# A change to a kernel

A Trainium2 kernel in raw Bass. Each change is traced through the code before it is run; then its result is given, and at the end why.

## The inputs

From the reference program:

~~~python
D_MODEL = 1024
BATCH = 1
SEQ = 256
DEPTH = 2
HEAD_DIM = 64
HGRN_WIDTH = D_MODEL // 4
HGRN_HEADS = HGRN_WIDTH // HEAD_DIM
HGRN_KEY_DIM = HEAD_DIM
HGRN_VAL_DIM = HEAD_DIM
HGRN_KEY_WIDTH = HGRN_HEADS * HGRN_KEY_DIM
HGRN_CHUNK = 64
ATTN_WIDTH = 3 * D_MODEL // 8
ATTN_HEADS = ATTN_WIDTH // HEAD_DIM
DILATED_PAIRS = ((128, 1), (512, 4), (2048, 16))
ATTN_BLOCK = 128
NUM_BUCKETS = 32
MAX_DISTANCE = 2048
SSM_WIDTH = D_MODEL - HGRN_WIDTH - ATTN_WIDTH
SSM_HEADS = SSM_WIDTH // HEAD_DIM
SSM_GROUPS = 2
SSM_STATE = 128
SSM_CONV = 4
SSM_CHUNK = 64
SSM_CONV_CH = SSM_WIDTH + 2 * SSM_GROUPS * SSM_STATE
MIX_WIDTH = HGRN_WIDTH + ATTN_WIDTH + SSM_WIDTH
IN_SIZES = (HGRN_KEY_WIDTH, HGRN_KEY_WIDTH, HGRN_WIDTH, HGRN_WIDTH, ATTN_WIDTH, ATTN_WIDTH, ATTN_WIDTH, SSM_WIDTH, SSM_CONV_CH, SSM_HEADS)
IN_COLS = 2 * HGRN_KEY_WIDTH + 2 * HGRN_WIDTH + 3 * ATTN_WIDTH + SSM_WIDTH + SSM_CONV_CH + SSM_HEADS
PEER_HEADS = 8
PEER_NKEYS = 128
PEER_DKEY = 128
def setup_inputs(seed=0):
    out = dict(first_inputs(seed))
    for name, value in second_inputs(seed + 1).items():
        if name != "x":
            out[name + "_2"] = value
    return out
def setup_inputs(seed=0):
    import zlib
    import numpy as np
    out = dict(_drawn_inputs(seed))
    spreads = {}
    factors = {'hgrn_norm_w': 5.056,
     'q_norm_w': 8.0,
     'k_norm_w': 8.0,
     'rel_bias': 2.783,
     'ssm_d': 4.402,
     'ffn_norm_w': 8.0,
     'ret_gn_2': 8.0,
     'sg_ln_2': 8.0,
     'norm_xa_2': 8.0,
     'norm_mem_2': 8.0,
     'norm_ffn_2': 3.745,
     'final_norm_2': 2.852}
    for name, (base, spread) in spreads.items():
        noise = np.random.default_rng([zlib.crc32(name.encode()), seed]).standard_normal(out[name].shape)
        drawn = base * np.exp(spread * noise) if base else spread * noise
        out[name] = jnp.asarray(drawn.astype(out[name].dtype))
    for name, factor in factors.items():
        out[name] = (out[name] * factor).astype(out[name].dtype)
    return out
~~~

## The kernel

This version passes the check below. Parts that the changes do not touch are left out, as marked.

~~~python
from collections import defaultdict
from contextlib import ExitStack, contextmanager
import numpy as np
import concourse.bass as bass
from concourse import mybir
ALU = mybir.AluOpType
ACT = mybir.ActivationFunctionType
AX = mybir.AxisListType
F32 = mybir.dt.float32
F32R = mybir.dt.float32r
U32 = mybir.dt.uint32
F16 = mybir.dt.float16
I32 = mybir.dt.int32
P = 128
T = 256
D = 1024
TT = T // P
KD = D // P
DEPTH = 2
# ... lines 20 to 31 left out
NKEYS, TOPK, PEER_HEADS = 128, 16, 8
# ... lines 33 to 37 left out
BLOCKS = NKEYS // 2
GROUP = 8
GROUPS_OF_TOKENS = T // GROUP
GATE_BANKS = (0, 1, 2, 3)
GATE_SCALE = 2.0 ** 14
FEW = GROUP // 2
SUMS = T // FEW
STAGES = 4
GATES = T * NKEYS // 2
HELD = BLOCKS // 2
# ... lines 48 to 50 left out
LEAD = HELD // 2 - 2
GATE_SPLIT = [LEAD, LEAD + 1]
QUARTER = [5 + s for s in range(SUMS)]
LATE_BY = [sum(QUARTER[2 * n + 1] <= 4 * i + 4 for n in range(GROUPS_OF_TOKENS)) for i in range(HELD - LEAD)]
LATE_BY[-1] = GROUPS_OF_TOKENS
LEAD_SPLIT = [1, 2, 3, 5, 6, 8, 9, 10, 12, 13]
LEAD_LOADS = [2, 0, 1, 3, 5, 4, 6, 7, 8, 9, 10, 12, 11, 13, *GATE_SPLIT]
LEAD_PLACE = {0: (1, 0), 1: (0, 1), 2: (0, 0), 3: (1, 1)}
for _n, _b in enumerate(LEAD_LOADS[4:]):
    LEAD_PLACE[_b] = LEAD_PLACE[_n]
# ... lines 61 to 66 stand in the diff
HELD_SLOTS = 4
BACK = {15 + 2 * k: k for k in range(8)}
IN2 = 3 * 256 + 2 * 256 + 2 * 512 + 512 + 3 * D
RET_HEADS, RET_V = 4, 128
# ... lines 71 to 79 left out
FRONT = [(j, n) for j, block in enumerate(HYBRID_BLOCKS[:8]) for n in range(2 if block[4] == 256 else 4)] + MIX_ORDER
QUERY_ORDER = [(10, 0), (10, 1), (11, 0), (11, 1), (10, 2), (10, 3), (11, 2), (11, 3)]
FRONT += QUERY_ORDER
FRONT_SLOTS = 6
EARLY, LATE = range(4), range(4, CONV_TILES)
HI_SLOTS, RAW_SLOTS, CHUNK_SIZE = 4, 8, 1024
# ... lines 86 to 138 left out
COLUMNS = {"w_in": IN1, "w_out": D, "peer_w_query": D, "w_in_2": IN2, "w_a_out_2": D, "w_b_out_2": D, "w_c_out_2": D,
# ... lines 140 to 158 left out
    def __init__(self, before=None):
        self.known = before
        self.marks, self.per, self.turns, self.semaphores = {}, {}, {}, {}
class Program:
# ... lines 163 to 165 left out
    def count(self, name=None, stream=None):
        counted = stream or self.own_name
        self.counts[counted] += 1
        if name:
            name = self.named(name)
            assert name not in self.steps.marks, name
            self.steps.marks[name] = (counted, [(loop, base[counted]) for loop, _, base in self.path],
                                      self.counts[counted])
        return self.steps.semaphores[counted], 16 if stream else 1
# ... lines 175 to 221 left out
    def at(self, name, back=0):
        if self.steps.known is None:
            return self.steps.semaphores["dma_start"], 1
        marks = self.steps.known.marks
        if self.named(name) in marks:
            return self.value(*marks[self.named(name)], back)
        last = [f"{name}@hybrid{DEPTH - 1}"]
        return self.value(*marks[next(k for k in (name, *last) if k in marks)], back)
# ... lines 230 to 257 left out
        at = 2 * (T + P) + REL + n * P
# ... lines 259 to 262 left out
        at = h * (T + P)
# ... lines 264 to 266 left out
    at = 4 * (T + P)
# ... lines 268 to 273 left out
def build(nc, dram, out, steps):
    ctx = ExitStack()
    with ctx:
        def sb(name, shape, dt=F32):
            return ctx.enter_context(nc.sbuf_tensor(name, shape, dt))
# ... lines 279 to 282 left out
        with nc.sbuf_tensor("h_t", [P, KD, T], F32) as HT:
            pass
        HT_LO = sb("h_t_lo", [P, KD, T], F32R)
        with nc.sbuf_tensor("ring_lo", [P, RAW_SLOTS, CHUNK_SIZE], F32R) as RAW_LO:
            pass
# ... lines 288 to 295 stand in the diff
        HPAR = sb("hybrid_params", [P, N_HYBRID])
        LB = sb("lower", [P, 16])
        STAT = sb("stat", [P, 128])
# ... lines 299 to 305 stand in the diff
        with ExitStack() as second:
            second.enter_context(nc.sbuf_tensor("before_ya", [P, 3 * 512], F32))
            YA_HI = second.enter_context(nc.sbuf_tensor("ya_hi", [P, 2, T], F32R))
        GELU = sb("gelu", [P, 2, 512])
        COEF_HI, COEF_LO = sb("coef_hi", [P, 2, 512], F32R), sb("coef_lo", [P, 2, 512], F32R)
        KEYS = sb("keys", [P, P])
        with nc.sbuf_tensor("out_lo", [P, OUT_SLOTS, D], F32R) as OUT_LO:
            pass
        with nc.sbuf_tensor("hot_second1", [P, GROUP, 2, P], F16) as HOT2_ODD:
            pass
        sb("odd_room", [P, 2 * GROUP * P])
        with nc.sbuf_tensor("hk_first", [P, T, 2], F16) as HK_FIRST, nc.sbuf_tensor("hk_second", [P, T, 2], F16) as HK_SECOND, \
                nc.sbuf_tensor("gate_parts", [P, 2, T, 2], F16) as PARTS:
            pass
        sb("parts_room", [P, 4 * T])
        HOT2 = (HOT2_EVEN, HOT2_ODD)
        with nc.sbuf_tensor("arena", [P, 32768 + STAGES * GROUP * 64], F32) as ARENA:
            pass
        with ExitStack() as second:
            def over(name, shape, dt=F32R):
                return second.enter_context(nc.sbuf_tensor(name, shape, dt))
# ... lines 327 to 330 left out
            W_HI = over("w_hi", [P, HI_SLOTS, CHUNK_SIZE])
# ... lines 332 to 335 left out
        with nc.sbuf_tensor("held_lo", [P, HELD, 512], F32R) as HELD_LO:
            pass
        with nc.sbuf_tensor("before_gate_hi", [P, 17 * 512], F32), nc.sbuf_tensor("gate_hi0", [P, D], F32R) as GATE_HI0, \
                nc.sbuf_tensor("lead_x_hi", [P, KD, T], F32R) as LEAD_X_HI, nc.sbuf_tensor("lead_x_lo", [P, KD, T], F32R) as LEAD_X_LO, \
                nc.sbuf_tensor("first_hi", [P, 2, D], F32R) as FIRST_HI:
            pass
        DOWN_HI, DOWN_LO = sb("down_hi", [P, 2, 2 * D], F32R), sb("down_lo", [P, 2, 2 * D], F32R)
        UP_HI, UP_LO = sb("up_hi", [P, 2, 2 * D], F32R), sb("up_lo", [P, 2, 2 * D], F32R)
        with nc.sbuf_tensor("held_hi", [P, HELD_SLOTS, 512], F32R) as HELD_HI:
            pass
        with nc.sbuf_tensor("gate_hi1", [P, D], F32R) as GATE_HI1, nc.sbuf_tensor("gate_hi2", [P, D], F32R) as GATE_HI2:
# ... lines 347 to 408 left out
        packed, at = [], 0
# ... lines 410 to 465 left out
        def front_hi(j, n):
            slot = FRONT.index((j, n)) % FRONT_SLOTS
            k, w = front_shape(j)
            return (OUT_LO, OUT_HI)[slot // 3][:, slot % 3, 0:k * w].rearrange("p (k w) -> p k w", w=w)
        def split_block(sp, l, j, n):
# ... lines 471 to 474 left out
            k, cols, slot = front_shape(j)[0], COLUMNS[name], 4 * (j % 2) + n
            ap = bass.AP(tensor=dram[name].tensor, offset=l * (D * cols) + k * n * P * cols + c0,
                         ap=[[cols, P], [P * cols, k], [1, w]])
            sp.e.dma_start(front_raw(j, n, RAW), ap).then_inc(*sp.count(f"h{j}c{n}_in", f"dma_w{slot}"))
        def front_high(a, *chunks):
            for j, n in chunks:
# ... lines 481 to 484 left out
                a.e.activation(front_hi(j, n), front_raw(j, n, RAW), ACT.Copy).then_inc(*a.count(f"h{j}c{n}_hi"))
        def front_low(v, *chunks):
            for j, n in chunks:
                v.e.wait_ge(*v.at(f"h{j}c{n}_hi"))
                v.e.tensor_tensor(front_raw(j, n, RAW_LO), front_raw(j, n, RAW), front_hi(j, n).bitcast(F32), ALU.subtract) \
                    .then_inc(*v.count(f"h{j}c{n}_lo"))
        def front_chunk(pe, j, n, tag, x, free=()):
# ... lines 492 to 496 left out
            hi, lo = front_hi(j, n), front_raw(j, n, RAW_LO)
            last = KD // k - 1
            if j in (0, 4, 5, 10, 11):
                for c in range(-(-w // P)):
                    cw = min(P, w - c * P)
                    for kc in range(k):
                        for i, (y, z) in enumerate(((hi, x[0]), (hi, x[1]), (lo, x[0]))):
                            m = pe.e.matmul(PS[0:cw, 2 * (j % 2) + c // 2, (c % 2) * T:(c % 2 + 1) * T],
                                            y[:, kc, c * P:c * P + cw], z[:, k * n + kc, :],
                                            start=n == 0 and c % 2 == 0 and kc == 0 and i == 0,
                                            stop=n == last and kc == k - 1 and i == 2, skip_group_check=True)
            else:
                for t in range(TT):
                    o = slice(t * P, (t + 1) * P)
                    for kc in range(k):
                        for i, (z, y) in enumerate(((x[0], hi), (x[0], lo), (x[1], hi))):
                            m = pe.e.matmul(PS[:, 2 * (j % 2) + t, 0:w], z[:, k * n + kc, o], y[:, kc, :],
                                            start=n == 0 and kc == 0 and i == 0, stop=n == last and kc == k - 1 and i == 2)
# ... lines 515 to 521 stand in the diff
                return (GATE_HI0, GATE_HI1, GATE_HI2)[(2 * (b - LEAD) + j) % 3][:, :]
# ... lines 523 to 528 stand in the diff
                n = 2 * (b - LEAD) + j - 3
                return f"act_half{LEAD + n // 2}{n % 2}" if n >= 0 else "h11_mm"
            n = 2 * LEAD_SPLIT.index(b) + j - LEAD_SLOTS
            return f"act_half{LEAD_SPLIT[n // 2]}{n % 2}" if n >= 0 else "h11_mm"
        def lead_raw(b, j, of):
            slot, part = LEAD_PLACE[b]
            return of[:, 4 * slot + 2 * part + j, :]
        def lead_high(a, b, js=(0, 1)):
            a.e.wait_ge(*a.at(f"down_in{b}"))
            for j in js:
                a.e.wait_ge(*a.at(lead_slot_free(b, j)))
                a.e.activation(lead_slot(b, j), lead_raw(b, j, RAW), ACT.Copy).then_inc(*a.count(f"lead_hi{b}{j}"))
        def lead_low(e, b, j):
            e.e.wait_ge(*e.at(f"lead_hi{b}{j}"))
            e.e.tensor_tensor(lead_raw(b, j, RAW_LO), lead_raw(b, j, RAW), lead_slot(b, j).bitcast(F32), ALU.subtract) \
                .then_inc(*e.count(f"lead_lo{b}{j}"))
        def lead_lows(p, sort):
            p.e.wait_ge(*p.at(sort))
            for b, j in LOWS[sort]:
                lead_low(p, b, j)
        def place_taken(b):
            users = [i for i in LOADS[:LOADS.index(b)] if LEAD_PLACE[i] == LEAD_PLACE[b]]
            slot, part = LEAD_PLACE[b]
            return f"act_mm{users[-1]}" if users else f"h{10 + slot}c{2 * part + 1}_mm"
        def held_block(sp, b, l):
            slot, part = LEAD_PLACE[b]
            ap = bass.AP(tensor=dram["peer_down"].tensor, offset=l * (NKEYS * NKEYS * D) + b * (2 * P * D),
                         ap=[[D, P], [P * D, 2], [1, D]])
            view = RING[:, slot, 2 * D * part:2 * D * (part + 1)].rearrange("p (j n) -> p j n", j=2)
            sp.e.dma_start(view, ap).then_inc(*sp.count(f"down_in{b}", f"dma_{'up' if part else 'down'}{slot}"))
        def peer_block(sp, which, b, slot, l, name=None):
            n = 2 * D
            if which == "down":
                ap = bass.AP(tensor=dram["peer_down"].tensor, offset=l * (NKEYS * NKEYS * D) + b * (2 * P * D),
                             ap=[[D, P], [P * D, 2], [1, D]])
                view = RING[:, slot, 0:n].rearrange("p (j n) -> p j n", j=2)
            else:
                ap = bass.AP(tensor=dram["peer_up"].tensor, offset=l * (NKEYS * NKEYS * D) + b * (2 * D),
# ... lines 567 to 572 stand in the diff
            early, late = s * FEW * 64, late_stage(s // 2) + s % 2 * FEW * 64
            whole = ARENA[:, early:early + 1]
            return bass.AP(tensor=whole.tensor, offset=whole.offset,
                           ap=[whole.ap[0], [late - early, 2], [64, FEW], [1, 64]])
        def gate_sums(s):
            return PS[:, GATE_BANKS[s % len(GATE_BANKS)], :].rearrange("p (k h n) -> p h k n", k=FEW, h=2)
        def raw(which, slot):
            return RING[:, slot, 0:2 * D] if which == "down" else RING[:, slot, 2 * D:4 * D]
        def act_bank(b):
            return 4 + b % 2
# ... lines 583 to 589 stand in the diff
        def held_slot(b):
            return HELD_HI[:, b % HELD_SLOTS, :]
        def up_raw(b, j):
            return RING[:, b % 2, (2 + j) * D:(3 + j) * D]
# ... lines 594 to 603 left out
        def enter_scaled(v, s, weight, t, half):
            v.e.wait_ge(*v.at(f"t{t}{half}@in{s}"))
            w = weight[:, 4 * half:4 * half + 4].unsqueeze(2).broadcast_to([P, 4, P])
            v.e.tensor_tensor(HT[:, 4 * half:4 * half + 4, t * P:(t + 1) * P],
                              PS[:, 4 + 2 * t + half, :].rearrange("p (k n) -> p k n", k=4), w, ALU.mult) \
                .then_inc(*v.count(f"m{t}{half}@in{s}"))
        def enter_high(a, s, half):
            for t in range(TT):
                o = (slice(None), slice(4 * half, 4 * half + 4), slice(t * P, (t + 1) * P))
                a.e.wait_ge(*a.at(f"m{t}{half}@in{s}"))
                a.e.activation(HT_HI[o], HT[o], ACT.Copy).then_inc(*a.count(f"h{t}{half}@in{s}"))
        def enter_low(v, s, t, half):
            o = (slice(None), slice(4 * half, 4 * half + 4), slice(t * P, (t + 1) * P))
            v.e.wait_ge(*v.at(f"h{t}{half}@in{s}"))
            v.e.tensor_tensor(HT_LO[o], HT[o], HT_HI[o].bitcast(F32), ALU.subtract).then_inc(*v.count(f"l{t}{half}@in{s}"))
# ... lines 619 to 677 left out
        def hybrid_params(p, l):
            p.e.dma_start(HPAR[:, :], bass.AP(tensor=dram["hybrid_par"].tensor, offset=l * (P * N_HYBRID),
                                              ap=[[N_HYBRID, P], [1, N_HYBRID]])) \
                .then_inc(*p.count(None, "dma_params"))
            p.e.dma_start(KEYS[:, :], bass.AP(tensor=dram["sub_keys"].tensor, offset=l * (P * P),
                                              ap=[[P, P], [1, P]])).then_inc(*p.count(f"params@in{l}", "dma_params"))
        def hybrid_pool(p):
            for l in p.layers("hybrid", DEPTH):
# ... lines 686 to 688 left out
                if l == 0:
                    p.e.wait_ge(*p.at("bias_out"))
                    p.e.dma_start(HANK, bass.AP(tensor=bias_rows.tensor, offset=0,
# ... lines 692 to 702 left out
                    p.e.wait_ge(*p.at("bias_ready"))
                    p.e.dma_start(bias_full, BIAS).then_inc(*p.count("bias_kept", "dma_bias_out"))
                p.e.wait_ge(*p.at("key_mm11"))
                p.e.wait_ge(*p.mine())
# ... lines 707 to 712 stand in the diff
                    p.e.dma_start(KEYS[:, 0:KD], bass.AP(tensor=dram["second_par"].tensor, offset=SECOND_PARAMS["norm_mix"][0],
                                                         ap=[[N_SECOND, P], [1, KD]])) \
                        .then_inc(*p.count(f"params@in{DEPTH}", "dma_params"))
        def hybrid_scalar(a, l):
# ... lines 717 to 719 left out
            if l == 0:
                a.e.wait_ge(*a.at("bias_mm@in0"))
                a.e.activation(ONE[0:AT_HEADS, 0:REL], PS[0:AT_HEADS, 3, 0:REL], ACT.Copy).then_inc(*a.count("bias_sb@in0"))
# ... lines 723 to 790 left out
            for s in (0, 64):
                a.e.activation(grams[s:s + 32, :, :, s + 32:s + 64],
                               PS[s:s + 32, 6:8, :].rearrange("p i (n t) -> p i n t", t=P)[:, :, :, s + 32:s + 64],
                               ACT.Copy).then_inc(*a.count("merge32" if s else None))
# ... lines 795 to 809 left out
            a.e.activation(HEADS, PS[:, 4, :], ACT.Copy).then_inc(*a.count())
# ... lines 811 to 841 left out
            for n in range(5):
                a.e.wait_ge(*a.at(f"pt{n}"))
                w = min(4, 18 - 4 * n) * P
                a.e.activation(PT.rearrange("p h k t -> p (h k t)")[:, n * 512:n * 512 + w], PS[:, PROB_BANKS[n], 0:w],
                               ACT.Copy).then_inc(*a.count(f"pt{n}_ev"))
# ... lines 847 to 877 left out
            a.e.activation(LEAD_X_HI[:, :, :], HT[:, :, :], ACT.Copy).then_inc(*a.count("lead_ht_hi"))
            lead_high(a, 0)
            for t in range(TT):
                for group in range(2):
                    a.e.wait_ge(*a.at(f"key_mm{t}{group}"))
                    for c in range(2):
                        to = SC[:, t, :, :].rearrange("p (h c) n -> p h c n", c=2)[:, 4 * group:4 * group + 4, c, :]
                        a.e.activation(to, PS[:, 4 - 4 * t + 2 * c + group, :].rearrange("p (h n) -> p h n", h=4), ACT.Copy) \
                            .then_inc(*a.count(f"key_ev{t}" if c and group else None))
                if t == 0:
                    lead_high(a, LEAD_SPLIT[0])
            def act_out(b):
                a.e.wait_ge(*a.at(f"act_mm{b}"))
                a.e.activation(act_of(b), PS[:, act_bank(b), :], ACT.Gelu_apprx_tanh).then_inc(*a.count(f"act_ev{b}"))
            lead_high(a, LEAD_SPLIT[1])
# ... lines 893 to 898 stand in the diff
                    lead_high(a, LEAD + 1, (0,))
                act_out(b)
                if b == LEAD - 3:
                    a.e.wait_ge(*a.at("best_off"))
                    a.e.activation(BESTV, OFF, ACT.Exp).then_inc(*a.count("best_exp"))
            def gates_out(s):
                if s // 2 >= STAGES and s % 2 == 0:
                    a.e.wait_ge(*a.at(f"late_out{s // 2 - STAGES}"))
                a.e.wait_ge(*a.at(f"sum{s}"))
                a.e.activation(gates_of(s), gate_sums(s), ACT.Copy, scale=1.0 / GATE_SCALE).then_inc(*a.count(f"gates{s}"))
            def acts_out(s):
# ... lines 910 to 933 stand in the diff
                    a.e.wait_ge(*a.at(out_slot_free(b, j)))
                a.e.activation(OUT_HI[:, out_slot(b, j), :], up_raw(b, j), ACT.Copy).then_inc(*a.count(f"up_hi{b}{j}"))
            def held_high(b):
                up_high(b, 0)
                if b < STAGES:
                    a.e.wait_ge(*a.at(f"late_out{GROUPS_OF_TOKENS - STAGES + b}"))
# ... lines 940 to 942 left out
                a.e.activation(held_slot(b), act_of(b), ACT.Copy).then_inc(*a.count(f"held_hi{b}"))
                up_high(b, 1)
            held_high(0)
            for b in range(LEAD, HELD):
                if 4 * (b - LEAD) + 3 > QUARTER[SUMS - 2]:
                    act_out(b)
# ... lines 949 to 956 stand in the diff
                    a.e.wait_ge(*a.at(f"down_in{HELD + slot}"))
                    high("down", slot, f"down_hi_first{slot}")
            a.e.wait_ge(*a.at("up_first0"))
            a.e.wait_ge(*a.at(f"out_mm{HELD - 5}1"))
            high("up", 0, "up_hi_first")
            def gelu(b, name):
                a.e.activation(GELU[:, b, :], PS[:, 4 + b, :], ACT.Gelu_apprx_tanh).then_inc(*a.count(name))
            def coef_high(b, name):
                a.e.activation(COEF_HI[:, b, :], GELU[:, b, :], ACT.Copy).then_inc(*a.count(name))
            a.e.wait_ge(*a.at("act_in_first"))
            with a.loop("peer", BLOCKS // 4 - 1):
# ... lines 968 to 977 left out
                high("up", 1, "up_hi1")
# ... lines 979 to 1003 left out
        def hybrid_tensor(pe, l):
# ... lines 1005 to 1219 left out
            def act_quarter(b, q):
# ... lines 1221 to 1224 left out
                for kc in range(4 * first, 4 * first + 4):
                    m = pe.e.matmul(PS[:, act_bank(b), j * T:(j + 1) * T],
                                    lead_raw(b, j, RAW)[:, kc * P:(kc + 1) * P], HT[:, kc, :],
                                    start=kc == 0, stop=kc == KD - 1)
                if q == 3:
                    m.then_inc(*pe.count(f"act_mm{b}"))
            def passes_quarter(b, q):
                j, first = divmod(q, 2)
                if q == 0:
                    pe.e.wait_ge(*pe.at("key_ev0" if b < 2 else f"act_ev{b - 2}"))
                if first == 0:
                    pe.e.wait_ge(*pe.at(f"lead_lo{b}{j}"))
# ... lines 1237 to 1243 stand in the diff
                    m.then_inc(*pe.count(f"act_half{b}{j}"))
# ... lines 1245 to 1251 stand in the diff
            for b in range(LEAD):
                if b == 0:
                    pe.e.wait_ge(*pe.at("lead_ht_lo"))
                for q in range(4):
# ... lines 1256 to 1263 left out
            for n in range(4 * (HELD - LEAD)):
                act_part(LEAD + n // 4, n % 4)
                for s in range(SUMS):
                    if QUARTER[s] == n:
                        sums(s)
            for b in range(HELD):
                for j in range(2):
                    pe.e.wait_ge(*pe.at(f"held_lo{b}"))
                    pe.e.wait_ge(*pe.at(f"up_lo{b}{j}"))
                    for t in range(TT):
                        o = slice(j * T + t * P, j * T + (t + 1) * P)
                        hi, lo = held_slot(b)[:, o], HELD_LO[:, b, o]
                        for half in range(2):
                            c = slice(half * 512, (half + 1) * 512)
                            w_hi, w_lo = OUT_HI[:, out_slot(b, j), c], OUT_LO[:, out_slot(b, j), c]
# ... lines 1279 to 1312 left out
            pe.e.wait_ge(*pe.at("ht_lo"))
# ... lines 1314 to 1345 left out
        def lower_bounds(v):
# ... lines 1347 to 1355 left out
            v.e.tensor_tensor(LB[:, 10:12], LB[:, 6:8], LB[:, 6:8], ALU.subtract).then_inc(*v.count())
            v.e.tensor_tensor(LB[:, 12:14], LB[:, 6:8], LB[:, 8:10], ALU.add).then_inc(*v.count())
            v.e.wait_ge(*v.mine())
            v.e.tensor_tensor(LB[:, 12:14], LB[:, 12:14], LB[:, 6:8], ALU.subtract).then_inc(*v.count())
            v.e.wait_ge(*v.at("bias_mm@in0"))
        def hybrid_vector(v, l):
# ... lines 1362 to 1685 left out
            v.e.tensor_tensor(HT[:, :, :], HT[:, :, :], ROOT.unsqueeze(1).broadcast_to([P, KD, T]), ALU.mult).then_inc(*v.count("ht"))
# ... lines 1687 to 1700 left out
            def hot(n):
                at = n * GROUP
                pairs = NUMBERS[:, :].rearrange("p (a b) -> p a b", b=2).unsqueeze(1).broadcast_to([P, GROUP, P // 2, 2])
                def each(ap):
                    return ap.unsqueeze(2).broadcast_to([P, GROUP, P // 2, 2])
                def paired(ap):
                    return ap.rearrange("p j (a b) -> p j a b", b=2)
                v.e.tensor_tensor(paired(MASK[:, n % 2, :, :]), pairs, each(HK_SECOND[:, at:at + GROUP, :]), ALU.is_equal) \
# ... lines 1709 to 1711 left out
                v.e.tensor_tensor(paired(HOT1[:, n % 2, :, :]), pairs, each(HK_FIRST[:, at:at + GROUP, :]), ALU.is_equal) \
                    .then_inc(*v.count())
                v.e.wait_ge(*v.at(f"mask{n}"))
                for part in range(2):
                    v.e.tensor_tensor(paired(HOT2[n % 2][:, :, part, :]), paired(MASK[:, n % 2, :, :]),
                                      each(PARTS[:, part, at:at + GROUP, :]), ALU.mult) \
# ... lines 1718 to 1722 left out
                    .then_inc(*v.count(f"fold{n}"))
                for k in range(1, w):
                    v.mark(f"fold{n + k}")
            for n in range(GROUPS_OF_TOKENS):
# ... lines 1727 to 1736 stand in the diff
            def low(which, slot, name):
                hi, lo = (DOWN_HI, DOWN_LO) if which == "down" else (UP_HI, UP_LO)
                v.e.tensor_tensor(lo[:, slot, :], raw(which, slot), hi[:, slot, :].bitcast(F32), ALU.subtract) \
                    .then_inc(*v.count(name))
            def held_low(b):
                up_low(b, 0)
                v.e.wait_ge(*v.at(f"held_hi{b}"))
                v.e.tensor_tensor(HELD_LO[:, b, :], act_of(b), held_slot(b).bitcast(F32), ALU.subtract) \
                    .then_inc(*v.count(f"held_lo{b}"))
                up_low(b, 1)
            held_low(0)
            fold(1, 1)
            for b in range(HELD):
                if b + 1 < HELD:
# ... lines 1751 to 1760 stand in the diff
                    low("down", slot, f"down_lo_first{slot}")
            v.e.wait_ge(*v.at("up_hi_first"))
            low("up", 0, "up_lo_first")
            v.e.wait_ge(*v.at(f"late_in{len(BACK) - 1}"))
            def coef(b, n2, name):
                act = GELU[:, b, :].rearrange("p (j t) -> p j t", j=2)
                v.e.tensor_tensor(act, act, G[:, :, bass.ds(n2, 2)].rearrange("p t j -> p j t"), ALU.mult) \
                    .then_inc(*v.count(name))
            def coef_low(b, name):
                v.e.tensor_tensor(COEF_LO[:, b, :], GELU[:, b, :], COEF_HI[:, b, :].bitcast(F32), ALU.subtract) \
                    .then_inc(*v.count(name))
            with v.loop("peer", BLOCKS // 4 - 1) as i:
                for b in range(2):
# ... lines 1774 to 1780 left out
                    low("up", 1 - b, f"up_lo{1 - b}")
            for b in range(2):
                v.e.wait_ge(*v.at(f"gelu_last{b}"))
                coef(b, NKEYS // 2 - 4 + 2 * b, f"coef_last{b}")
# ... lines 1785 to 1797 left out
        def top_keys(v, t):
# ... lines 1799 to 1863 left out
            v.e.tensor_tensor(U1, C, ROW, ALU.subtract).then_inc(*v.count())
# ... lines 1865 to 1897 left out
            v.e.tensor_scalar(KEPT, KEPT, NKEYS - 1, None, ALU.bitwise_and).then_inc(*v.count())
# ... lines 1899 to 1941 left out
        def split_scalar(a, g):
# ... lines 1943 to 1945 left out
            a.e.activation(W_HI[:, g % HI_SLOTS, :], RAW[:, g % RAW_SLOTS, :], ACT.Copy).then_inc(*a.count(f"c{g}_hi"))
        def split_vector(v, g):
            v.e.wait_ge(*v.at(f"c{g}_hi"))
            v.e.tensor_tensor(RAW_LO[:, g % RAW_SLOTS, :], RAW[:, g % RAW_SLOTS, :],
                              W_HI[:, g % HI_SLOTS, :].bitcast(F32), ALU.subtract).then_inc(*v.count(f"c{g}_lo"))
        def wide(ap):
            return ap.rearrange("p k t -> p (k t)")
        def norm_squares(a, tag, ready, only=None, to=SCR):
# ... lines 1954 to 2036 left out
        def add_half(v, name, bank, half, last, first=None, rooted=False):
            for t in range(TT):
                v.e.wait_ge(*v.at(first if first and t == 0 else last))
# ... lines 2040 to 2084 left out
        def second_scalar(a):
# ... lines 2086 to 2103 left out
            def mem_high(l, ready):
                for t, half in PIECES:
                    o = (slice(None), slice(4 * half, 4 * half + 4), slice(t * P, (t + 1) * P))
                    a.e.wait_ge(*a.at(ready(t, half)))
                    a.e.activation(MT_HI[o], MT[o], ACT.Copy).then_inc(*a.count(f"mt{l}_h{t}{half}"))
            for l in range(DEPTH):
# ... lines 2110 to 2145 left out
                for j in MIXED:
# ... lines 2147 to 2158 left out
                    if j == 13:
                        a.e.wait_ge(*a.at(f"conv{l}"))
                        a.e.activation(YA_HI[:, :, :], YA, ACT.Copy).then_inc(*a.count(f"ya{l}_hi"))
                    if j == 14:
                        upto(l, "s", 13, 3)
                        for t in range(TT):
                            o = (slice(None), slice(0, 4), slice(t * P, (t + 1) * P))
                            a.e.wait_ge(*a.at(f"rr{l}_m{t}"))
                            a.e.activation(BRANCH_HI[o], RT[o], ACT.Copy).then_inc(*a.count(f"rr{l}_h{t}"))
# ... lines 2168 to 2277 left out
        def second_tensor(pe):
            HEAD_IN = (HT_HI, HT_LO)
            def channels(key, bank, x=HEAD_IN, free=(), between=None):
# ... lines 2281 to 2284 left out
                hi, lo = chunk_view(g, 256, W_HI[:, g % HI_SLOTS, :]), chunk_view(g, 256, RAW_LO[:, g % RAW_SLOTS, :])
# ... lines 2286 to 2294 left out
            def tokens(key, bank, k0, first, last, x=HEAD_IN, free=(), first_half=None):
# ... lines 2296 to 2299 left out
                hi, lo = chunk_view(g, 512, W_HI[:, g % HI_SLOTS, :]), chunk_view(g, 512, RAW_LO[:, g % RAW_SLOTS, :])
# ... lines 2301 to 2534 left out
        def branch(pe, l, tag, half, n, bank, first, last, x, free):
# ... lines 2536 to 2539 left out
            hi, lo = chunk_view(g, 512, W_HI[:, g % HI_SLOTS, :]), chunk_view(g, 512, RAW_LO[:, g % RAW_SLOTS, :])
# ... lines 2541 to 2547 left out
        def second_vector(v):
# ... lines 2549 to 2557 left out
            def center(tag, src, dst, n, at):
# ... lines 2559 to 2573 left out
                for i in range(n):
                    v.e.tensor_scalar(dst(i), src(i), MER[:, 0, 640 + 2 * i:641 + 2 * i],
                                      STAT[:, sd + i:sd + i + 1], ALU.subtract, ALU.mult).then_inc(*v.count())
# ... lines 2577 to 2600 left out
            for l in range(DEPTH):
# ... lines 2602 to 2732 left out
                for t in range(TT):
                    o = (slice(None), slice(0, 4), slice(t * P, (t + 1) * P))
                    v.e.wait_ge(*v.at(f"rr{l}_h{t}"))
                    v.e.tensor_tensor(BRANCH_LO[:, 2:6, t * P:(t + 1) * P], RT[o], BRANCH_HI[o].bitcast(F32),
                                      ALU.subtract).then_inc(*v.count(f"rr{l}_l{t}"))
# ... lines 2738 to 2757 left out
                def merged_low(half, *key):
                    upto(l, *key)
                    for t in range(TT):
                        o = (slice(None), slice(4 * half, 4 * half + 4), slice(t * P, (t + 1) * P))
                        v.e.wait_ge(*v.at(f"mg{l}_h{t}{half}"))
                        v.e.tensor_tensor(HT_LO[o], PS[:, MERGE_BANKS[half] + t, :].rearrange("p (k n) -> p k n", k=4),
                                          HT_HI[o].bitcast(F32), ALU.subtract).then_inc(*v.count(f"mg{l}_l{t}{half}"))
# ... lines 2765 to 2868 left out
        def _(eng):
            sp = Program(eng, "sync", steps)
            eng.dma_start(X[:, :, :], dram["x"].rearrange("b (t p) d -> p (b t) d", p=P)) \
                .then_inc(*sp.count(None, "dma_start"))
            eng.dma_start(COMMON[:, :], dram["common"]).then_inc(*sp.count("start_in", "dma_start"))
            eng.dma_start(PHASE[0:BUCKETS, 0:REL], dram["hybrid_const"][0:BUCKETS, 2 * (T + P):2 * (T + P) + REL]) \
                .then_inc(*sp.count(None, "dma_const"))
            eng.dma_start(STAT[0:BUCKETS, 0:AT_HEADS], dram["rel_bias"]).then_inc(*sp.count(None, "dma_const"))
            eng.dma_start(LB[:, 0:4], dram["lower_bounds"]).then_inc(*sp.count("bias_in", "dma_const"))
            for l in sp.layers("hybrid", DEPTH):
                for j in range(len(HYBRID_BLOCKS)):
# ... lines 2880 to 2882 left out
                    if j == 1:
                        sp.e.wait_ge(*sp.at("bias_mm@in0"))
                        sp.e.wait_ge(*sp.at("hybrid_start"))
                        sp.e.dma_start(PHASE[:, 0:N_HYBRID_CONST], dram["hybrid_const"]) \
                            .then_inc(*sp.count("phase_in", "dma_const"))
                n = len(HYBRID_BLOCKS)
                for b in LOADS:
# ... lines 2890 to 2899 stand in the diff
                        sp.e.dma_start(late_gates[:, n * GROUP * 64:(n + 1) * GROUP * 64], ARENA[:, late_stage(n):late_stage(n) + GROUP * 64]) \
                            .then_inc(*sp.count(f"late_out{n}", f"dma_late{n % STAGES}"))
# ... lines 2902 to 2910 stand in the diff
                            sp.e.wait_ge(*sp.at(f"fold{HELD - 1}"))
                            for late in range(GROUPS_OF_TOKENS - STAGES, GROUPS_OF_TOKENS):
                                sp.e.wait_ge(*sp.at(f"late_out{late}"))
                        sp.e.dma_start(ARENA[:, k * n:(k + 1) * n], late_gates[:, k * n:(k + 1) * n]) \
                            .then_inc(*sp.count(f"late_in{k}", "dma_back"))
                for b in range(2):
                    sp.e.wait_ge(*sp.at(f"up_lo{HELD - 2 + b}1"))
                    peer_block(sp, "up", HELD + b, b, l, f"up_first{b}")
                sp.e.wait_ge(*sp.at("down_lo_first0"))
                with sp.loop("peer", BLOCKS // 4 - 1) as i:
                    for b in range(2):
                        sp.e.wait_ge(*sp.at(f"down_lo{b}", back=1))
                        peer_block(sp, "down", i * 2 + (BLOCKS // 2 + 2 + b), b, l, f"down{b}")
                    sp.e.wait_ge(*sp.at("up_lo0", back=1))
                    peer_block(sp, "up", i * 2 + (BLOCKS // 2 + 2), 0, l, "up0")
                    sp.e.wait_ge(*sp.at("up_lo1"))
                    peer_block(sp, "up", i * 2 + (BLOCKS // 2 + 3), 1, l, "up1")
# ... lines 2928 to 2945 left out
        def _(eng):
# ... lines 2947 to 2954 left out
            a.e.activation(SCR[:, 0, :], SCR[:, 0, :], ACT.Copy, scale=STAT[:, 54:55]).then_inc(*a.count("result0"))
# ... lines 2956 to 3014 left out
def kernel(**inputs):
# ... lines 3016 to 3018 left out
    def program(steps):
        nc = bacc.Bacc("TRN2", target_bir_lowering=False, num_devices=1, dynamic_dma_scratch_size=4096)
        dram = {k: nc.dram_tensor(f"in_{k}", v.shape, F32, kind="ExternalInput").ap() for k, v in arrays.items()}
# ... lines 3022 to 3029 left out
~~~

## The check

Each version is built for the chip and then run in the instruction-level simulator with its race detector on. The run must end, and the outputs must be finite and agree with the reference within bounds. A version can fail by a data race, a semaphore race, a deadlock, NaN or inf, wrong values, a read of memory that it has not written, or a refusal by the build. The simulator fills memory that was never written with NaN and refuses most reads of bytes that still belong to an earlier tile. The race detector takes semaphore waits and drains, with what follows from them, as order. Queue order serves between TensorE's matmuls and transposes, except in the row-tile case below; on another engine it does not order a compute instruction's write after an earlier compute instruction's read, whatever the distance. It also counts as data races, when nothing orders them, two engines on one PSUM bank and 32-partition quadrant, reads included; two matmuls from different row tiles of one tiling mode into one bank and quadrant; and two Pool instructions in which different Q7 cores both read or both write the same 16 partitions, the cores being counted from each operand's start partition. A wait on an engine's compute instruction covers its earlier compute instructions. Most reads of SBUF or PSUM bytes last written under another tensor's name are refused, padding included.

## Change 1, to the kernel above

~~~diff
--- before.py
+++ after.py
@@ -61,6 +61,8 @@
 LEAD_PLACE.update((b, (b % 2, 0)) for b in range(len(LEAD_LOADS), HELD + 2))
 LOADS = LEAD_LOADS + list(range(len(LEAD_LOADS), HELD + 2))
 LEAD_SLOTS = 5
+FIRST_TURN = GATE_SPLIT[-1] + 1
+OWN_X = FIRST_TURN + 2
 LOWS = {"sort_keys0": ((1, 0), (1, 1), (2, 0), (2, 1), (3, 0), (3, 1), (5, 0)), "sort_pairs0": ((5, 1), (6, 0), (6, 1)),
         "sort_keys1": ((8, 0), (8, 1), (9, 0), (9, 1), (10, 0), (10, 1), (12, 0)), "sort_pairs1": ((12, 1), (13, 0), (13, 1))}
 OUT_SLOTS = 3
@@ -288,8 +290,6 @@
         RING = sb("ring", [P, 2, 4096])
         RAW = RING[:, :, :].rearrange("p a (b n) -> p (a b) n", n=CHUNK_SIZE)
         COMMON = sb("common_sb", [P, N_COMMON])
-        with nc.sbuf_tensor("hot_second0", [P, GROUP, 2, P], F16) as HOT2_EVEN:
-            pass
         with nc.sbuf_tensor("h_t_expert", [P, KD, T], F32R) as HT_EXPERT:
             pass
         PHASE = sb("phase_sb", [P, max(N_PHASE_CONST, KD * T)])
@@ -299,7 +299,8 @@
         with nc.sbuf_tensor("one_hot", [P, 3072], F32) as ONE:
             pass
         with nc.sbuf_tensor("hot_first", [P, 2, GROUP, P], F16) as HOT1, \
-                nc.sbuf_tensor("hot_mask", [P, 2, GROUP, P], F16) as MASK:
+                nc.sbuf_tensor("hot_mask", [P, 2, GROUP, P], F16) as MASK, \
+                nc.sbuf_tensor("hot_second0", [P, GROUP, 2, P], F16) as HOT2_EVEN:
             pass
         with nc.sbuf_tensor("out_hi", [P, OUT_SLOTS, D], F32R) as OUT_HI:
             pass
@@ -515,7 +516,25 @@
             m.then_inc(*pe.count(f"h{j}c{n}_mm"))
             if n == last:
                 pe.mark(f"h{j}_mm")
+        def turn_of(b, j):
+            return 2 * (b - FIRST_TURN) + j
+        def turn_slot(n):
+            if n == 1:
+                return GATE_HI1[:, :]
+            return (RAW_LO[:, 6, :], RAW_LO[:, 7, :], OUT_LO[:, 1, :])[(n - 2) % 3 if n else 2]
+        def turn_free(n):
+            if n == 0:
+                last = max(2 * i + j for i in range(len(LEAD_SPLIT)) for j in range(2) if (2 * i + j) % LEAD_SLOTS == 1)
+                return f"act_half{LEAD_SPLIT[last // 2]}{last % 2}"
+            if n == 1:
+                return f"act_half{LEAD}1"
+            if n < 4:
+                return f"act_mm{max(i for i in LEAD_LOADS if LEAD_PLACE[i] == (1, 1))}"
+            n -= 4 if n == 4 else 3
+            return f"act_half{FIRST_TURN + n // 2}{n % 2}"
         def lead_slot(b, j):
+            if b >= FIRST_TURN:
+                return turn_slot(turn_of(b, j))
             if b == 0:
                 return FIRST_HI[:, j, :]
             if b in GATE_SPLIT:
@@ -523,6 +542,8 @@
             n = (2 * LEAD_SPLIT.index(b) + j) % LEAD_SLOTS
             return (OUT_LO[:, n, :] if n < OUT_SLOTS else OUT_HI[:, n - OUT_SLOTS + 1, :])
         def lead_slot_free(b, j):
+            if b >= FIRST_TURN:
+                return turn_free(turn_of(b, j))
             if b == 0:
                 return "ht"
             if b in GATE_SPLIT:
@@ -567,6 +588,10 @@
                              ap=[[NKEYS * D, P], [1, n]])
                 view = RING[:, slot, n:2 * n]
             sp.e.dma_start(view, ap).then_inc(*sp.count(name, f"dma_{which}{slot}"))
+        def held_up(sp, l, b, j, landed):
+            ap = bass.AP(tensor=dram["peer_up"].tensor, offset=l * (NKEYS * NKEYS * D) + b * (2 * D) + j * D,
+                         ap=[[NKEYS * D, P], [1, D]])
+            sp.e.dma_start(up_raw(b, j), ap).then_inc(*sp.count(f"up_in{b}{j}", landed))
         def late_stage(n):
             return 32768 + (n % STAGES if n >= STAGES else n - STAGES) * GROUP * 64
         def gates_of(s):
@@ -583,7 +608,7 @@
         def act_of(b):
             return ARENA[:, GATES + 512 * b:GATES + 512 * (b + 1)]
         def out_slot(b, j):
-            return (2 * b + j) % OUT_SLOTS
+            return (2 * b + j + 2) % OUT_SLOTS
         def out_slot_free(b, j):
             n = 2 * b + j - OUT_SLOTS
             return f"out_mm{n // 2}{n % 2}"
@@ -707,6 +732,8 @@
                 p.e.tensor_tensor(LB[:, 15:16], COMMON[:, 0:1], COMMON[:, 0:1], ALU.add).then_inc(*p.count())
                 for sort in LOWS:
                     lead_lows(p, sort)
+                for b in range(FIRST_TURN, HELD):
+                    lead_low(p, b, 1)
                 if l + 1 < DEPTH:
                     hybrid_params(p, l + 1)
                 else:
@@ -893,6 +920,8 @@
             for b in range(LEAD):
                 if b in LEAD_SPLIT and b not in LEAD_SPLIT[-2:]:
                     lead_high(a, LEAD_SPLIT[LEAD_SPLIT.index(b) + 2])
+                if b == 5:
+                    a.e.activation(HT_EXPERT[:, :, :], HT[:, :, :], ACT.Copy).then_inc(*a.count("ht_hi"))
                 if b == LEAD - 2:
                     lead_high(a, LEAD)
                 if b == LEAD - 1:
@@ -910,24 +939,20 @@
                 for b in range(LEAD, HELD):
                     if (QUARTER[s - 1] if s else -1) < 4 * (b - LEAD) + 3 <= QUARTER[s]:
                         act_out(b)
-            for n in range(GROUPS_OF_TOKENS + 1):
-                if n >= 2:
-                    gates_out(2 * n - 3)
-                    acts_out(2 * n - 3)
-                if n == 0:
-                    lead_high(a, LEAD + 1, (1,))
-                if n == 0:
-                    acts_out(0)
-                if n:
-                    gates_out(2 * n - 2)
-                    if n > 1:
-                        acts_out(2 * n - 2)
-            gates_out(SUMS - 1)
+            lead_high(a, LEAD + 1, (1,))
+            lead_high(a, FIRST_TURN, (0,))
+            for s in range(SUMS):
+                gates_out(s)
+                if s < SUMS - 1:
+                    acts_out(s)
+                n = s // 2 + 1
+                if s % 2 == 0 and n < 2 * (HELD - FIRST_TURN):
+                    lead_high(a, FIRST_TURN + n // 2, (n % 2,))
             def high(which, slot, name):
                 to = DOWN_HI if which == "down" else UP_HI
                 a.e.activation(to[:, slot, :], raw(which, slot), ACT.Copy).then_inc(*a.count(name))
             def up_high(b, j):
-                a.e.wait_ge(*a.at(f"up_in{b}{j}" if b >= 2 else f"up_in{b}"))
+                a.e.wait_ge(*a.at(f"up_in{b}{j}" if b else "up_in0"))
                 if b < 2:
                     a.e.wait_ge(*a.at(f"sum{SUMS - 1}"))
                 if 2 * b + j >= OUT_SLOTS:
@@ -949,8 +974,6 @@
             for b in range(HELD):
                 if b + 1 < HELD:
                     held_high(b + 1)
-                if b == HELD - 10:
-                    a.e.activation(HT_EXPERT[:, :, :], HT[:, :, :], ACT.Copy).then_inc(*a.count("ht_hi"))
                 if b in (HELD - 7, HELD - 4):
                     slot = int(b == HELD - 4)
                     a.e.wait_ge(*a.at("out_mm151"))
@@ -1237,7 +1260,8 @@
                 hi, lo = lead_slot(b, j), lead_raw(b, j, RAW_LO)
                 for kc in range(4 * first, 4 * first + 4):
                     o = slice(kc * P, (kc + 1) * P)
-                    for n, (w, x) in enumerate(((hi, LEAD_X_HI), (hi, LEAD_X_LO), (lo, LEAD_X_HI))):
+                    x_hi, x_lo = (LEAD_X_HI, LEAD_X_LO) if b < OWN_X else (HT_EXPERT, HT_LO)
+                    for n, (w, x) in enumerate(((hi, x_hi), (hi, x_lo), (lo, x_hi))):
                         m = pe.e.matmul(PS[:, act_bank(b), j * T:(j + 1) * T], w[:, o], x[:, kc, :],
                                         start=kc == 0 and n == 0, stop=kc == KD - 1 and n == 2)
                 if first:
@@ -1245,7 +1269,9 @@
                 if q == 3:
                     pe.mark(f"act_mm{b}")
             def act_part(b, q):
-                if b == 0 or b in LEAD_SPLIT or b in GATE_SPLIT:
+                if b == 0 or b in LEAD_SPLIT or b >= LEAD:
+                    if b == OWN_X and q == 0:
+                        pe.e.wait_ge(*pe.at("ht_lo"))
                     passes_quarter(b, q)
                 else:
                     act_quarter(b, q)
@@ -1727,10 +1753,19 @@
                 hot(n)
                 if n == 0:
                     lead_low(v, LEAD + 1, 1)
+                if n == 1:
+                    v.e.wait_ge(*v.at("ht_hi"))
+                    v.e.wait_ge(*v.at(f"act_mm{max(b for b in range(1, LEAD) if b not in LEAD_SPLIT)}"))
+                    v.e.tensor_tensor(HT_LO[:, :, :], HT[:, :, :], HT_EXPERT[:, :, :].bitcast(F32), ALU.subtract) \
+                        .then_inc(*v.count("ht_lo"))
+                if n % 2 == 0:
+                    lead_low(v, FIRST_TURN + n // 2, 0)
             v.e.wait_ge(*v.at(f"gates{SUMS - 1}"))
             fold(0, 1)
             def up_low(b, j):
                 v.e.wait_ge(*v.at(f"up_hi{b}{j}"))
+                if (b, j) == (1, 0):
+                    v.e.wait_ge(*v.at(f"act_half{HELD - 1}1"))
                 v.e.tensor_tensor(OUT_LO[:, out_slot(b, j), :], up_raw(b, j),
                                   OUT_HI[:, out_slot(b, j), :].bitcast(F32), ALU.subtract) \
                     .then_inc(*v.count(f"up_lo{b}{j}"))
@@ -1751,10 +1786,6 @@
                     held_low(b + 1)
                 if 2 * b + 2 < HELD:
                     fold(2 * b + 2, 2)
-                if b == HELD - 10:
-                    v.e.wait_ge(*v.at("ht_hi"))
-                    v.e.tensor_tensor(HT_LO[:, :, :], HT[:, :, :], HT_EXPERT[:, :, :].bitcast(F32), ALU.subtract) \
-                        .then_inc(*v.count("ht_lo"))
                 if b in (HELD - 7, HELD - 4):
                     slot = int(b == HELD - 4)
                     v.e.wait_ge(*v.at(f"down_hi_first{slot}"))
@@ -2890,10 +2921,13 @@
                     sp.e.wait_ge(*sp.at(place_taken(b)))
                     held_block(sp, b, l)
                     if b == len(LEAD_LOADS) + 1:
-                        for slot in range(2):
-                            last = max(i for i in LEAD_LOADS if LEAD_PLACE[i] == (slot, 1))
-                            sp.e.wait_ge(*sp.at(f"act_mm{last}"))
-                            peer_block(sp, "up", slot, slot, l, f"up_in{slot}")
+                        last = max(i for i in LEAD_LOADS if LEAD_PLACE[i] == (0, 1))
+                        sp.e.wait_ge(*sp.at(f"act_mm{last}"))
+                        peer_block(sp, "up", 0, 0, l, "up_in0")
+                    if b == HELD:
+                        for j in range(2):
+                            sp.e.wait_ge(*sp.at(f"act_half{HELD - 2 + j}{1 - j}"))
+                            held_up(sp, l, 1, j, f"dma_w{6 + j}")
                     i = b - 2 - LEAD
                     for n in range(LATE_BY[i - 1] if i > 0 else 0, LATE_BY[i] if i >= 0 else 0):
                         sp.e.wait_ge(*sp.at(f"gates{2 * n + 1}"))
@@ -2902,9 +2936,7 @@
                 for b in range(2, HELD):
                     for j in range(2):
                         sp.e.wait_ge(*sp.at(f"up_lo{b - 2}{j}"))
-                        ap = bass.AP(tensor=dram["peer_up"].tensor, offset=l * (NKEYS * NKEYS * D) + b * (2 * D) + j * D,
-                                     ap=[[NKEYS * D, P], [1, D]])
-                        sp.e.dma_start(up_raw(b, j), ap).then_inc(*sp.count(f"up_in{b}{j}", f"dma_w{2 + 2 * (b % 2) + j}"))
+                        held_up(sp, l, b, j, f"dma_w{2 + 2 * (b % 2) + j}")
                     if b - 2 in BACK:
                         k, n = BACK[b - 2], GATES // len(BACK)
                         if k == 0:
~~~

### Trace

1. Hunks in order.
 - Constants: FIRST_TURN and OWN_X are new.
 - HOT2_EVEN moves from the bytes under PHASE to the bytes behind HOT1 and MASK.
 - `turn_of`, `turn_slot` and `turn_free` are new, and `lead_slot`/`lead_slot_free` take blocks from FIRST_TURN on.
 - `held_up` is new; `out_slot` is shifted by 2.
 - Pool gains `lead_low(p, b, 1)` for the late blocks.
 - ScalarE makes HT_EXPERT at b == 5 of the lead loop; its gate loop is rewritten with the late `lead_high` calls, and `up_high` waits differently for block 1.
 - TensorE uses HT_EXPERT/HT_LO from OWN_X and passes for every b >= LEAD.
 - VectorE makes HT_LO at hot n == 1 and the even lows; `up_low` gains a wait.
 - Sync loads block 1's up rows at b == HELD on dma_w6/dma_w7.

2. Numbers. HELD = 32, LEAD = 14, GATE_SPLIT = [14, 15], FIRST_TURN = 16, OWN_X = 18, SUMS = 64, QUARTER[s] = 5 + s. LEAD_LOADS has 16 entries. LEAD_PLACE chains to (0,0): 2,6,10,14; (0,1): 1,4,8,11,15; (1,0): 0,5,9,13; (1,1): 3,7,12. Blocks 16 to 33 take (b%2, 0).

3. Aliases. HT is released before HT_LO, and RAW_LO before RING, so each low is made in place. RAW_LO rows: (1,1) is rows 6,7; (0,1) rows 2,3; late blocks use rows 0,1 or 4,5. Do turn slots hit live rows? Rows 6,7 last hold block 12; `turn_free(2)` and `(3)` give act_mm12, and no later load has place (1,1). This closes.

4. Turn slots. n=0 is OUT_LO[1], n=1 GATE_HI1, then 6, 7, OUT_LO[1] cyclically.
 - n=0: lead slot 1 last used at index 16, which is LEAD_SPLIT[8] = 12, half 0: act_half120, matching.
 - n=1: GATE_HI1 held block 14 j=1: act_half141, matching.
 - n=4 waits turn 0 (act_half160); n=5 waits turn 2; n=31 waits turn 28. Each is the slot's previous user.
 - OUT_LO's 12288 bytes cover HOT2_ODD (4096) plus `odd_room` (8192 in all allotted to the first pair by bytes: 4096 of HOT2_ODD, the rest unused) and HK/PARTS (4096). OUT_LO[1] lies in the unused half, so no hot tensor is hit.

5. HOT2_EVEN. GROUP·2·P·2 bytes = 4096; HOT1 and MASK are 4096 each; the sum 12288 equals GELU + COEF_HI + COEF_LO, so there is room. HOT2_EVEN now lies on OUT_HI[2], which is lead slot 4, last used at index 19: block 13 half 1. Does hot(0) wait for act_half131? MASK already lies on OUT_HI[1], slot 3, last used by block 13 half 0, so the earlier code needs an order on block 13 there. Whether that wait names half 0 or the whole block stands in the lines left out before `def hot`; it is not visible. This stays the open risk. At the other end `up_high` for b < 2 waits sum63, which covers the last HOT2_EVEN read.

6. HT_EXPERT lies on PHASE, 8192 bytes. It is now written while sorting still runs. A reader of PHASE in that time would race; none is printed after "ht", and the constants there are the hybrid's. ScalarE read HT only after "ht" for LEAD_X_HI, and program order puts b == 5 later. Not fully visible, but nothing printed contradicts it.

7. HT_LO in place destroys HT. Readers of raw HT: `act_quarter` for blocks 4, 7, 11. The wait names max non-split b = 11: act_mm11, and ht_hi covers ScalarE. TensorE's lead start waited lead_ht_lo, so that read is covered too. Block 18 q 0 waits ht_lo, which follows ht_hi. Blocks 14 to 17 read LEAD_X, overwritten only by HELD_LO and later tensors, after sum63.

8. Deadlock by hand. TensorE: quarter n, block 14 + n//4, sum s after quarter 5+s. Turn n is read at quarter 8+2n. ScalarE makes it after gates(2n−2), whose sum stands at quarter 2n+3. The slot's free mark (turn n−3) ends at quarter 2(n−3)+9 = 2n+3, issued before that sum. No cycle.
 - First: lead_high(16,0) needs down_in16, so act_mm14 at quarter 3; block 15 j=1 needs lead_lo151 after hot(0); both precede quarter 8.
 - Middle, b=24: load waits act_mm22 at quarter 35, and ScalarE makes turn 16 after gates30. Sync serves b=23's late outs first: i=7, n=12,13, gates27. That is before gates30, so it holds; gates31 belongs to b=24's own late outs, after its load.
 - Last: turn 31 at s=60 (n=31 < 32); s=62 gives 32, skipped. All 32 halves are made once.
 VectorE's `lead_low(16+n//2, 0)` after hot(n) needs gates(2n−2), served by earlier hots.

9. acts_out: block b falls at s = 4(b−14)−2; b=15 at s=2, b=30 at s=62, b=31 by the later loop (71 > 67). b=14 at s=0. Each once. Gates even s >= 8 wait late_out{s/2−4}: s=62 needs late_out27, issued at b=30; sync's wait for act_half310 at b=32 delays only late outs 30 and 31, and held_high(0) and (1) need 28 and 29. No cycle.

10. Up rows. Block 1 j=0 goes to row 6: last turn there 29, block 30 j=1, wait act_half301. j=1 to row 7: turn 30, act_half310. Both match `f"act_half{HELD - 2 + j}{1 - j}"`. Block 0 rows 2,3 wait act_mm15. The waits up_in10/up_in11 match `up_high`; no user of up_in1 is printed. dma_w6/7 last counted front chunks, consumed long before.

11. `out_slot`: (0,0) is 2, (0,1) 0, (1,0) 1, (1,1) 2. OUT_LO[1] is live until turn 31, and `up_low(1,0)` waits act_half311; OUT_LO[0] and [2] follow sum63 through up_hi. Reuse three later waits `out_slot_free`, unchanged by the shift. HELD_HI over GATE_HI1 is written after sum63, when turn 1 is done.

12. Names and operands. Slots are written and read as RAW_LO, OUT_LO or GATE_HI1; Pool reads SBUF only, all partitions alike. In-place lows precede the next load, since place_taken waits the act_mm of the place's last user, and TensorE had waited lead_lo. PSUM banks are unchanged; the Trainium skill's PSUM page makes engines on one bank and quadrant collide, and act_ev{b−2} still parts ScalarE from TensorE.

13. Weighing. Every printed slot, wait and count agrees. The riskiest new access is HOT2_EVEN on OUT_HI[2] against block 13 half 1, closed only by an unseen wait; if that fails, the failure is a data race. The riskiest printed one, OUT_LO[1], closes on `v.e.wait_ge(*v.at(f"act_half{HELD - 1}1"))`. A pass is forecast.

Verdict before the run: it passes the check (chance of passing: 68 in 100).

### Result

The version passed the check. It also gave the right result on a Trainium2 chip.

## Why change 1 passed

A near version failed with a data race:

~~~text
RaceCondition: Single-core race (core 0)
WRITE(out_lo) without proper synchronization with prior op READ(out_lo) which is Pool instruction #54, but this WRITE is only synchronized with Pool instructions through #53.
Prior Instruction I-1617 :  PL TensorTensor wait:S[scalar]>=307 out=[dt.float32r@ring_lo_set+5120:[[8192, 128], [1, 1024]]] in=[dt.float32@ring_set+5120:[[8192, 128], [1, 1024]], dt.float32@out_lo_set+1024:[[3072, 128], [1, 1024]]] op=AluOpType.subtract  update:S[pool]++1
[cut]
~~~

From that version to this one:

~~~diff
--- before.py
+++ after.py
@@ -609,5 +609,5 @@
             return ARENA[:, GATES + 512 * b:GATES + 512 * (b + 1)]
         def out_slot(b, j):
-            return (2 * b + j) % OUT_SLOTS
+            return (2 * b + j + 2) % OUT_SLOTS
         def out_slot_free(b, j):
             n = 2 * b + j - OUT_SLOTS
@@ -1765,4 +1765,6 @@
             def up_low(b, j):
                 v.e.wait_ge(*v.at(f"up_hi{b}{j}"))
+                if (b, j) == (1, 0):
+                    v.e.wait_ge(*v.at(f"act_half{HELD - 1}1"))
                 v.e.tensor_tensor(OUT_LO[:, out_slot(b, j), :], up_raw(b, j),
                                   OUT_HI[:, out_slot(b, j), :].bitcast(F32), ALU.subtract) \
~~~

The tightest place is `OUT_LO[:, 1, :]`, the high part of the last turn (31, block 31 half 1). Pool reads it in `lead_low(p, 31, 1)` and TensorE reads it in quarters 70 and 71. VectorE later writes the same tensor with the up rows' low parts. Those writes follow `up_hi`, which for the halves (0, 0) and (0, 1) waits only that row's load and `sum{SUMS - 1}`. Sum 63 is issued after quarter 68, when TensorE has waited for `lead_lo301` but not yet for `lead_lo311`.

The near version shows the gap. Its `out_slot(0, 1)` was 1. The message has Pool reading `out_lo_set+1024`, which is slot 1, and writing `ring_lo_set+5120`, which is row 5, an odd block's half 1. The write was ordered only through Pool #53. Turns 7, 19 and 31 fit those addresses, and only 31 is still uncovered. The cut message does not name the writer, which is likely `up_low(0, 1)`.

Here `+ 2` makes slot 1's first user (1, 0), and `v.e.wait_ge(*v.at(f"act_half{HELD - 1}1"))` stands before that write. TensorE waited for `lead_lo311` before that half, so the wait covers both readers. The rule, from the check: a write after another engine's read needs a semaphore wait, or what follows from one.

The trace in hindsight. Step 11 decided it: slots 2, 0, 1, 2 for the first four halves, with slot 1 live until turn 31 and closed by the wait on `act_half311`. Recounted, the places, turn slots, quarters, late outs and up-row waits agree. One statement of step 7 is false: LEAD_X is not overwritten only by HELD_LO and later tensors after sum63. The waits on `late_out{GROUPS_OF_TOKENS - STAGES + b}` in `held_high` put HELD_HI on the late stages at 32768, and so HELD_LO, 16384 floats before it, on `act_of`. With 17 * 512 + D floats in front of them, LEAD_X_HI and LEAD_X_LO lie on `act_of(19)` to `act_of(26)`, which ScalarE writes from s = 18 on. This is harmless, because `act_out(19)` waits `act_mm19`, which TensorE issues after blocks 14 to 17. Step 11 also passed over gates 8 to 11, which by the same layout are written over GATE_HI1 before HELD_HI is; sum 8 follows quarter 13, and turn 1 ends at quarter 11. Steps 5 and 6 rested on left-out lines: the wait before `hot(0)` that should cover block 13 half 1, and any late reader of PHASE. The simulator's pass settles both for its race detector; the right result on the chip agrees but proves no order. Step 13 ranked the unseen HOT2_EVEN wait above OUT_LO[1], though the near version broke at the latter.

To carry over. When a freed slot of a later stage's buffer is lent to an earlier stage for longer, find the slot's last reader on every engine, and check that the later stage's first write to that slot waits for that reader or for something ordered after it, not merely for a neighbouring event such as the last sum.
